# A change to a kernel

A Trainium2 kernel in raw Bass. Each change is traced through the code before it is run; then its result is given, and at the end why.

## The inputs

From the reference program:

~~~python
D_MODEL = 1024
BATCH = 1
SEQ = 1024
DEPTH = 1
DEC_BATCH = 8
DEC_SEQ = 1
PAST_LEN = 4096
PAGE_SIZE = 128
ATTN_WIDTH = D_MODEL // 2
POOL_WIDTH = D_MODEL - ATTN_WIDTH
N_HEADS = 8
HEAD_DIM = ATTN_WIDTH // N_HEADS
POOL_WINDOWS = (2, 4, 8, 16)
N_POOL_GROUPS = len(POOL_WINDOWS)
POOL_GROUP_DIM = POOL_WIDTH // N_POOL_GROUPS
POOL_STATE_LEN = max(POOL_WINDOWS) - 1
D_FF = -(-8 * D_MODEL // 768) * 256
IN_COLS = 3 * ATTN_WIDTH + N_HEADS + POOL_WIDTH
QBLOCK = 128
DEEPNORM_ALPHA = (2.0 * DEPTH) ** 0.25
DEEPNORM_BETA = (8.0 * DEPTH) ** -0.25
LN_EPS = 1e-5
NEG_INF = -1e30
kernel_name = "hymba_fox_poolformer_deepnorm_step"
~~~

The reference program's inputs, by name, type and shape:

~~~text
x_prompt: float32 [1, 1024, 1024]
x_sample: float32 [8, 1, 1024]
cache_k: float32 [1, 320, 128, 8, 64]
cache_v: float32 [1, 320, 128, 8, 64]
cache_logf: float32 [1, 320, 128, 8]
state_pool: float32 [1, 8, 15, 512]
page_table: int32 [8, 32]
w_in: float32 [1, 1024, 2056]
b_f: float32 [1, 8]
w_pool: float32 [1, 4, 128, 128]
pool_scale: float32 [1, 512]
w_o: float32 [1, 1024, 1024]
ln1_g: float32 [1, 1024]
ln1_b: float32 [1, 1024]
w_gate: float32 [1, 1024, 2816]
w_up: float32 [1, 1024, 2816]
w_down: float32 [1, 2816, 1024]
ln2_g: float32 [1, 1024]
ln2_b: float32 [1, 1024]
~~~

## The kernel

This version passes the check below. Parts that the changes do not touch are left out, as marked.

~~~python
from contextlib import ExitStack
import numpy as np
import concourse.bass as bass
from concourse import mybir
F32 = mybir.dt.float32
F32R = mybir.dt.float32r
I32 = mybir.dt.int32
U32 = mybir.dt.uint32
ALU = mybir.AluOpType
ACT = mybir.ActivationFunctionType
AX = mybir.AxisListType
P = 128
D = 1024
KC = D // P
ROWS = 1024
RT = ROWS // P
# ... lines 17 to 20 left out
PAIRS = H // 2
STEPS = 2 * RT
GROUPS = 4
# ... lines 24 to 28 left out
NKP = NPAGE // KP
KS = 3
KE = 4
NE = 3
EARLY = NE * NKP
# ... lines 34 to 41 left out
NWT = 3 * PAIRS + GROUPS
WS = 3
# ... lines 44 to 49 left out
TILES = list(range(3 * PAIRS)) + [3 * PAIRS + g for g in reversed(range(GROUPS))]
CATORDER = (0, 1, 2, 7, 6, 5, 3, 4)
SLOTS = PAIRS * STEPS
def product_steps():
    share = [RT + 4 - s % RT for s in range(STEPS) for _ in range(2)]
    chunks, last = {}, {}
    for p in range(PAIRS):
        positions = range(3 * p + 3, 3 * p + 6) if p + 1 < PAIRS else range(3 * PAIRS, NWT)
# ... lines 58 to 66 left out
CHUNKS, LASTSLOT = product_steps()
ENTRY = {n + WS: x for n, x in LASTSLOT.items() if n + WS < NWT}
# ... lines 69 to 98 left out
LATE = NB * NKP - EARLY
# ... lines 100 to 103 left out
ESLOTS = [x for x in range(8, 48) if x % STEPS not in (0, 1, 11, 12, 13)]
EMUL = tuple(ESLOTS[n * len(ESLOTS) // EARLY] for n in range(EARLY))
ERED = tuple(x + 1 for x in EMUL)
# ... lines 107 to 152 left out
def build(nc, t):
    ctx = ExitStack()
    with ctx:
# ... lines 156 to 159 left out
        XH = sb("XH", [P, KC, XW], F32R)
        XL = sb("XL", [P, KC, XW], F32R)
        WR = sb("WR", [P, WS, D])
        WH = sb("WH", [P, WS, D], F32R)
        WL = sb("WL", [P, WS, D], F32R)
        R2 = sb("R2", [P, 6, D], F32R)
        ACC = sb("ACC", [P, RT, D])
        AR = sb("AR", [P, 10 * D + 16])
# ... lines 168 to 210 left out
        S = PSM[:, 0:2, :].rearrange("p a n -> p (a n)")
        def third(n, m):
            return PSM[:, TBANKS[(3 * n + m) % 3], 0:TH]
        def tile_slot(n):
            return (n + 2) % WS
# ... lines 216 to 229 left out
        def raw_weight(e):
            return (e + 2) % WS
        def weight_slot(kind, f):
            if kind == "D":
                return (WH[:, 2, :], WL[:, 2, :]) if f % 2 == 0 else (R2[:, 4, :], R2[:, 5, :])
            n = "GU".index(kind)
            return WH[:, n, :], WL[:, n, :]
        def weight_source(kind, f):
            return t["ffn"][f, "GUD".index(kind)]
# ... lines 239 to 250 left out
        VST = AR[:, 8 * D:9 * D]
        KN = AR[:, 9 * D:10 * D]
        VN = [ACC[:, 5, :], AR[:, 7 * D:8 * D]]
        QX = ACC[:, 6, :]
        KX = [ACC[:, 7, :], ACC[:, 4, :]]
# ... lines 256 to 260 left out
        scanmask = VN[1]
        cum = PR[:].rearrange("p t h -> p (t h)")[:, 0:P]
        SST = sc[:, 0:NWT * NB].rearrange("p (j b) -> p j b", b=NB)
        KE_SLOTS = [ACC[:, 2, :], ACC[:, 3, :], WR[:, 2, :], WR[:, 1, :]]
        EARLY_SCORES = [PR[:], PDN[:].rearrange("p a q n -> p (a q n)").rearrange("p (t h) -> p t h", h=H)]
        WIN_AT = (8 * D + 8, 9 * D + 16)
        SN = AR[0:NB, 2 * D:2 * D + NWT * P]
# ... lines 268 to 280 left out
        def raw_product(n, m):
            kind, p = n % 3, n // 3
            dst = ACC[:, TILES[n] - 3 * PAIRS + GROUPS, :] if n >= 3 * PAIRS else (QX, KX[p % 2], VST)[kind]
            return dst[:, m * TH:min((m + 1) * TH, ROWS)]
# ... lines 285 to 304 left out
        order, torder = ["F"], ["F", ("kn", 0)]
        for x, p, s in slots():
            order += [("s", x)] if x < SLOTS else []
            torder += [("g", x - 4)] if x in (4, 5) else []
            torder += [("vn", p)] if s == 1 and p < PAIRS else []
            torder += [("ct", p - 1)] if s == 2 and p >= 1 else []
            torder += [("kn", p + 1)] if s == 11 and p + 1 < PAIRS else []
# ... lines 312 to 314 left out
        T = numbered(torder + [("ct", PAIRS - 1), ("sn", 0), ("sn", 1), "un"] + [("x1", i) for i in range(RT)])
# ... lines 316 to 319 left out
        def raw_slot(e):
            return e % WS if e < KC + 2 * WS else 0
# ... lines 322 to 325 left out
        xswf_ld, small_ld, raw_ld = sem("xswf_ld"), sem("small_ld"), [sem(f"raw_ld{n}") for n in range(WS)]
# ... lines 327 to 329 left out
        s_full, s_free, pt_full, pt_free, o_full, o_free = (
            sem(n) for n in ("s_full", "s_free", "pt_full", "pt_free", "o_full", "o_free"))
        tb_full, tb_free = sem("tb_full"), sem("tb_free")
# ... lines 333 to 339 left out
        kn_st, vn_st, e_done, inv_done = sem("kn_st"), sem("vn_st"), sem("e_done"), sem("inv_done")
        pads, u_win, u_tail, d_done = sem("pads"), sem("u_win"), sem("u_tail"), sem("d_done")
# ... lines 342 to 348 left out
        ffn_ld = [sem(f"ffn_ld{n}") for n in range(WS)]
# ... lines 350 to 369 left out
        def _(sp):
# ... lines 371 to 379 left out
            for dst, src in ((xs_raw, t["xsT"]), (wf_raw, t["wf"])):
                sp.dma_start(dst, src).then_inc(xswf_ld, 16)
            def entry(e):
                if e >= WS:
                    before = max(n for n in range(e) if raw_slot(n) == raw_slot(e))
                    sp.wait_ge(ent_lo, before + 1)
                if e == 1 or e > KC:
                    src = t["w_in"][TILES[0 if e == 1 else e - KC]]
                else:
                    src = t["xT"][:, max(0, e - 1), :]
                sp.dma_start(WR[:, raw_slot(e), :], src).then_inc(raw_ld[raw_slot(e)], 16)
            def row_bias(p, hh):
                sp.dma_start(NF[hh], negF_d[2 * p + hh:2 * p + hh + 1, :].to_broadcast([P, ROWS])).then_inc(nf_ld[hh], 16)
            for e in range(WS):
                entry(e)
            for dst, src in ((bfc[:], t["bf"]), (scanmask, t["scanmask"]), (cum, t["cum"]),
                             (ident[:], t["ident"]), (causal, t["causal"]), (psc[:], t["pscale"]),
                             (gumask[:], t["gumask"]), (page[:], t["page"]), (LNEW[:], t["newmask"]), (blkmask[:], t["blkmask"])):
                sp.dma_start(dst, src).then_inc(small_ld, 16)
            def query_weights(p):
                if p == 0:
                    sp.wait_ge(ent_lo, KC + WS + 1)
                elif p == 1:
                    sp.wait_ge(ent_lo, KC + 2 * WS)
# ... lines 404 to 420 left out
            for e in range(WS, KC + 2 * WS):
# ... lines 422 to 426 left out
            entry(KC + 2 * WS)
            query_weights(1)
            sp.wait_ge(cons_hi, 2)
            for dst, src in ((RC, t["rcnt"]), (SEL, t["sel"])):
                sp.dma_start(dst, src).then_inc(mix_ld, 16)
            query_weights(2)
            query_weights(3)
            for x, p, s in slots():
                if x == 6:
                    sp.wait_ge(tb_full, T["g", 1] + 1)
# ... lines 437 to 445 left out
                for n in range(2 * WS + 1, NWT):
                    if ENTRY[n - 1] + 2 == x:
# ... lines 448 to 454 left out
                for n in range(KE, EARLY):
                    if ERED[n - KE] == x:
# ... lines 457 to 461 left out
                if x == ERED[-1] + 1:
                    early_scores(NE - 1)
                    sp.wait_ge(k_mul, EARLY)
# ... lines 465 to 469 left out
            def keys(n):
                if n >= KS:
                    pages(EARLY + n, KR, n % KS, t["cache_k"], k_ld, k_red, EARLY + n - KS + 1)
                else:
                    pages(EARLY + n, KR, n, t["cache_k"], k_ld)
            def weight_tile(e):
                kind, f, _ = WORDER[e]
                if e >= WS:
                    sp.wait_ge(ffn_lo, e - WS + 1)
                sp.dma_start(WR[:, raw_weight(e), :], weight_source(kind, f)).then_inc(ffn_ld[raw_weight(e)], 16)
            sp.wait_ge(ent_lo, KC + NWT)
            sp.wait_ge(k_red, EARLY)
# ... lines 482 to 485 left out
            for i in range(HRT):
                if i == 2:
                    sp.wait_ge(tb_full, T["ct", PAIRS - 1] + 1)
                    sp.wait_ge(vn_st, 16 * PAIRS)
# ... lines 490 to 494 left out
            sp.wait_ge(tb_free, T["un"] + 1)
# ... lines 496 to 533 left out
            for u in range(LAST):
                b, o = divmod(u, WIN)
                for e in range(WS, len(WORDER)):
                    if WORDER[e - WS][2] + 3 == u:
# ... lines 538 to 549 left out
                if u == FACTORS1 + 1:
                    sp.wait_ge(e_g1, 1)
                    sp.dma_start(svec, t["ln1_b"].to_broadcast([NB, D])).then_inc(e_ld, 16)
                for n in range(TS, len(STREAM)):
                    if SUNIT[STREAM[n - TS]] + 1 == u:
                        stream_tile(n)
                if u == LNVEC2:
                    sp.wait_ge(ffn_lo, len(WORDER))
                    sp.dma_start(LG2, t["ln2_g"].to_broadcast([P, D])).then_inc(ln2_ld, 16)
                    sp.dma_start(LB2, t["ln2_b"].to_broadcast([P, D])).then_inc(ln2_ld, 16)
                if u == TSTART:
                    sp.wait_ge(e_x1, 1)
                    sp.dma_start(svec, t["ln2_g"].to_broadcast([NB, D])).then_inc(e_vec_ld, 16)
                if u == SAMPLE2 + 3:
                    sp.wait_ge(e_g1, 2)
                    sp.dma_start(svec, t["ln2_b"].to_broadcast([NB, D])).then_inc(e_vec_ld, 16)
                if b >= NB:
                    continue
                for n in range(KS, LATE):
                    if u == KRED[n - KS] + 1:
                        keys(n)
                for c in range(2, NCH + 2):
                    n = b * NCH + c
                    if o == VLOAD[c - 2] and n < NB * NCH:
                        pages(n, VR, n % 2, t["cache_v"], v_ld, v_used, n - 1)
                for n in range(NE + 1, NB):
                    if u == Q_LOAD[n - NE - 1]:
                        queries(n)
                if o == SUBTRACT + 2 and b + 1 < NE:
                    sp.wait_ge(m_sub, 2 * b + 2)
                    sp.dma_start(sc, SC_d[b + 1]).then_inc(sc_ld, 16)
                if o == G_LOAD and b + 2 < NB:
                    sp.wait_ge(m_max, b + 2)
                    sp.dma_start(GB[:].rearrange("p t h -> p (t h)"), G_d[b + 2]).then_inc(gb_ld, 16)
            sp.wait_ge(e_y, 1)
            sp.dma_start(t["y_s"], xs2).then_inc(e_st, 16)
            for i in range(RT):
                if i + 1 < RT:
                    sp.wait_ge(n2_b, i + 1)
                else:
                    sp.wait_ge(n2_last, 1)
                sp.dma_start(t["y_p"][i * P:(i + 1) * P, :], ACC[:, i, :]).then_inc(y_st, 16)
            sp.wait_ge(y_st, 16 * RT)
            sp.wait_ge(e_st, 16)
            sp.wait_ge(misc_st, 16 * 4)
            sp.wait_ge(sn_st, 16 * 3)
            sp.wait_ge(kn_st, 16 * PAIRS)
            sp.wait_ge(vn_st, 16 * PAIRS)
        @block.gpsimd
        def _(pool):
            link = Chain(pool, pool_chain)
            for tile, value in ((ones, 1.0), (PN, 0.0)):
                pool.memset(tile[:], value).then_inc(consts, 1)
            pool.memset(eps[:], EPS).then_inc(consts, 1)
            pool.dma_start(page_row[:], t["page_row"]).then_inc(idx_ld, 16)
            pool.wait_ge(idx_ld, 16)
            for m in range(2):
                pool.indirect_dma_start(LF[:, m, :], None, t["logf"],
                                        bass.IndirectOffsetOnAxis(ap=page_row[:, m:m + 1].bitcast(U32), axis=0)
                                        ).then_inc(logf_ld, 16)
            pool.dma_start(t["p_s"][:, 0:STATE - 1, :], t["state3"][:, 1:STATE, :]).then_inc(misc_st, 16)
            pool.wait_ge(f_done, 2)
            pool.dma_start(negF_d, fnf[:, 0:ROWS]).then_inc(negF_st, 16)
# ... lines 613 to 623 stand in the diff
                    pool.wait_ge(ke_ld[n % KE], 16 * KP * (n // KE + 1))
                    keys = KE_SLOTS[n % KE]
                else:
                    m = n - EARLY
                    pool.wait_ge(k_ld[m % KS], 16 * KP * (m // KS + 1))
                    keys = KR[m % KS]
                if c == 0:
                    pool.wait_ge(qb_ld, 16 * (b + 1))
# ... lines 632 to 647 stand in the diff
                    pool.wait_ge(conv_lo, 6 * (p + 1) + 3)
                for n in range(2 * WS, NWT):
                    if ENTRY[n] + 2 == x and x < ESLOTS[-1]:
                        pool.wait_ge(ent_lo, KC + n + 1)
                for n in range(EARLY):
                    if EMUL[n] == x:
                        multiply(n)
            pool.wait_ge(kn_st, 16 * PAIRS)
            for at in WIN_AT:
                pool.memset(AR[:, at - 8:at], 0.0).then_inc(pads, 1)
            pool.wait_ge(pads, 2)
            for g in reversed(range(GROUPS)):
                n = NWT - 1 - g
                pool.wait_ge(pt_free, 3 * n + 3)
                if g + 1 < GROUPS:
                    pool.wait_ge(s_full, U["w", g + 1] + 1)
                u = ACC[:, GROUPS + g, :]
                pool.tensor_copy(UT[:, g, 0:STATE], u[:, ROWS - STATE:]).then_inc(u_tail, 1)
                at = WIN_AT[0]
                link(pool.tensor_copy(AR[:, at:at + 1], u[:, 0:1]))
                ins = pool.tensor_tensor(AR[:, at + 1:at + ROWS], u[:, 1:], u[:, 0:ROWS - 1], ALU.add)
                for n in range(1, g + 1):
                    link(ins)
                    src, dst = WIN_AT[(n + 1) % 2], WIN_AT[n % 2]
                    ins = pool.tensor_tensor(AR[:, dst:dst + ROWS], AR[:, src:src + ROWS],
                                             AR[:, src - 2 ** n:src + ROWS - 2 ** n], ALU.add)
                ins.then_inc(u_win, 1)
            pool.wait_ge(tb_free, T["un"] + 1)
            pool.dma_start(t["p_p"], UN).then_inc(misc_st, 16)
            pool.wait_ge(tb_free, T["sn", 1] + 1)
            qkv = SN[:, 0:3 * PAIRS * P].rearrange("b (p c n) -> b c p n", p=PAIRS, c=3)
            for c, dst in ((1, t["k_s"]), (2, t["v_s"])):
                pool.dma_start(dst.rearrange("b (p n) -> b p n", p=PAIRS), qkv[:, c]).then_inc(sn_st, 16)
            pool.dma_start(t["p_s"][:, STATE - 1, :], SN[:, 3 * PAIRS * P:]).then_inc(sn_st, 16)
            def rest(e):
                kind, f, _ = WORDER[e]
                hi, lo = weight_slot(kind, f)
                pool.wait_ge(ffn_hi, e + 1)
                pool.tensor_tensor(lo, WR[:, raw_weight(e), :], hi.bitcast(F32), ALU.subtract).then_inc(ffn_lo, 1)
            pool.wait_ge(sc_st, 16 * NE)
            for tile, value in ((PND, 0.0), (PD, 1.0)):
                pool.memset(tile, value).then_inc(consts, 1)
            for e in range(2):
                rest(e)
            pool.wait_ge(n1_b, RT)
            pool.memset(VS, 0.0).then_inc(vs_zero, 1)
            for u in range(UNITS):
                for e in range(2, len(WORDER)):
                    if WORDER[e][2] + 1 == u:
                        rest(e)
                if u in KMUL:
                    multiply(EARLY + KMUL.index(u))
            for i in range(RT - 1):
                pool.wait_ge(n2_y, i + 1)
                if i == 0:
                    pool.wait_ge(ln2_ld, 32)
                pool.tensor_tensor(ACC[:, i, :], ACC[:, i, :], LB2, ALU.add).then_inc(n2_b, 1)
        @block.scalar
        def _(act):
            def entry_hi(e):
                act.wait_ge(raw_ld[raw_slot(e)], raw_count(e))
                if e == 1 or e > KC:
                    n = 0 if e == 1 else e - KC
                    if n >= WS:
                        act.wait_ge(pt_full, 3 * (n - WS) + 3)
                    dst = WH[:, tile_slot(n), :]
                else:
                    dst = XH[:, max(0, e - 1), 0:ROWS]
                act.copy(dst, WR[:, raw_slot(e), :]).then_inc(ent_hi, 1)
            def keep(n, m):
                act.wait_ge(pt_full, 3 * n + m + 1)
                if n == 0:
                    act.wait_ge(small_lo, 2)
                elif 3 <= n < 3 * PAIRS:
                    kind, p = n % 3, n // 3
                    if kind == 0:
                        act.wait_ge(conv_lo, 6 * (p - 1) + 4)
                    elif kind == 2:
                        act.wait_ge(tb_full, T["vn", p - 1] + 1)
                    elif p >= 2:
                        act.wait_ge(conv_lo, 6 * (p - 2) + 6)
                        act.wait_ge(tb_full, T["kn", p - 2] + 1)
                elif n >= 3 * PAIRS:
                    g = TILES[n] - 3 * PAIRS
                    if g == 0:
                        act.wait_ge(tb_full, T["kn", PAIRS - 1] + 1)
                    act.wait_ge(conv_lo, 6 * (PAIRS - 1) + (6 if g == 0 else 4) if g in (0, 2) else 6 * (PAIRS - 1))
                    if g == 1:
                        act.wait_ge(ob_full, O["pv", SLOTS - STEPS - 1] + 1)
                        act.wait_ge(vn_st, 16 * (PAIRS - 1))
                if m < 2:
                    act.copy(raw_product(n, m), third(n, m)).then_inc(pt_free, 1)
                else:
                    act.copy(SST[:, TILES[n], :], third(n, m)[:, LASTW:])
                    act.copy(raw_product(n, m), third(n, m)[:, 0:LASTW]).then_inc(pt_free, 1)
            def query_hi(p, hh):
                a = slice(64 * hh, 64 * hh + 64)
                act.wait_ge(pt_free, 9 * p + 3)
                if p >= 1:
                    act.wait_ge(s_full, U["s", STEPS * (p - 1) + RT * hh + RT - 1] + 1)
                act.copy(R2[a, 3 * hh, :], QX[a, :]).then_inc(conv_hi, 1)
            def key_hi(p, hh, n):
                a, b = slice(64 * hh, 64 * hh + 64), slice(64 - 64 * hh, 128 - 64 * hh)
                act.wait_ge(pt_free, 9 * p + 6)
# ... lines 752 to 762 stand in the diff
                    act.wait_ge(g_st, 16 * NB)
                elif p == 2:
                    act.wait_ge(k_red, EARLY)
                act.copy(ACC[:, p, :], TB).then_inc(tb_free, 1)
            def output_hi(m):
                act.wait_ge(wo_ld, 16 * (m + 1))
                if m == 0:
                    act.wait_ge(pt_full, 3 * (NWT - 1))
                elif m < 3:
                    act.wait_ge(pt_full, 3 * NWT)
                    act.wait_ge(s_full, U["s", SLOTS - 1] + 1)
                else:
                    act.wait_ge(o_full, OINDEX[(HRT - 1, 0) if m == 3 else (RT - 1, 1)] + 1)
                hi = (WH[:, 0:2, :], R2[:, 0:2, :], R2[:, 4:6, :], WH[:, 0:2, :], R2[:, 0:2, :])[m]
                act.copy(hi, WR[:, 0:2, :]).then_inc(wo_hi, 1)
            def cat_rows_hi(half, k):
                act.wait_ge(pt_full, 3 * NWT)
                if k < PAIRS:
                    act.wait_ge(tb_free, T["ct", k] + 1)
                else:
                    act.wait_ge(s_free, U["w", k - GROUPS] + 1)
                hc = slice(half * HALF, (half + 1) * HALF)
                act.copy(XH[:, k, hc], ACC[:, k, hc]).then_inc(cat_hi, 1)
            act.wait_ge(xswf_ld, 32)
            act.copy(XH[:, :, ROWS:], xs_raw.rearrange("p (k n) -> p k n", k=KC)).then_inc(small_hi, 1)
            act.copy(wfH[:].rearrange("p k n -> p (k n)"), wf_raw).then_inc(small_hi, 1)
            for e in range(KC + WS):
                entry_hi(e)
            act.wait_ge(small_ld, 16 * 10)
            act.copy(identR[:], ident[:]).then_inc(cons_hi, 1)
            act.copy(causalR[:], causal).then_inc(cons_hi, 1)
            for m in range(3):
                keep(0, m)
            act.wait_ge(f_z, 1)
            act.activation(fb, fa, ACT.Exp, scale=-1.0).then_inc(f_t, 1)
            query_hi(0, 0)
            act.wait_ge(f_u, 1)
            act.activation(fa, fnf, ACT.Ln).then_inc(f_l, 1)
            for m in range(3):
                keep(1, m)
            key_hi(0, 0, 0)
            key_hi(0, 0, 1)
            query_hi(0, 1)
            key_hi(0, 1, 0)
            key_hi(0, 1, 1)
            entry_hi(KC + WS)
            for m in range(3):
                keep(2, m)
            key_rows(0)
            entry_hi(KC + WS + 1)
            entry_hi(KC + WS + 2)
            for x, p, s in slots():
                if x < SLOTS:
                    w = (x % RT + 1) * P
                    act.wait_ge(s_free, U["s", x] + 1)
                    act.activation(L[x % 2][:, 0:w], L[x % 2][:, 0:w], ACT.Exp, scale=-1.0,
                                   bias=negm[:, x % 2:x % 2 + 1], accum_out=rsum[:, x % 2:x % 2 + 1]
# ... lines 820 to 825 stand in the diff
                    for n, m, k in CHUNKS[p, 2 * s]:
                        if k == KC - 1:
                            keep(n, m)
                v = x - 1
                if 0 <= v < SLOTS and v % 2:
                    w = (v % RT + 1) * P
                    act.wait_ge(tb_full, T["t", v] + 1)
                    if v >= 2:
                        act.wait_ge(ob_full, O["pv", v - 2] + 1)
                    act.copy(PT[1][:, 0:w], TB[:, 0:w]).then_inc(tb_free, 1)
                if x < SLOTS:
                    for n, m, k in CHUNKS[p, 2 * s + 1]:
                        if k == KC - 1:
                            keep(n, m)
                if s == 10 and p + 1 < PAIRS:
                    query_hi(p + 1, 0)
                if s in (11, 12) and p + 1 < PAIRS:
                    key_hi(p + 1, 0, s - 11)
                if s == 15 and p + 1 < PAIRS:
                    query_hi(p + 1, 1)
                if s == 0 and 1 <= p < PAIRS:
                    key_hi(p, 1, 0)
                    key_hi(p, 1, 1)
                for n in range(2 * WS, NWT):
                    if ENTRY[n] == x:
                        entry_hi(KC + n)
                if x == SLOTS - 3:
                    output_hi(0)
            for k in CATORDER[:3]:
                cat_rows_hi(0, k)
            keep_pair(PAIRS - 1)
            for k in CATORDER[3:]:
                cat_rows_hi(0, k)
            output_hi(1)
            for k in CATORDER:
                cat_rows_hi(1, k)
            output_hi(2)
            def tile_hi(e):
                kind, f, _ = WORDER[e]
                act.wait_ge(ffn_ld[raw_weight(e)], 16 * (e // WS + 1))
                if e < 2:
                    act.wait_ge(o_full, OINDEX[RT - 1, 3] + 1)
                if kind == "G" and f >= 1:
                    act.wait_ge(g_full, f)
                elif kind == "U" and f >= 1:
                    act.wait_ge(u_full, f)
                elif kind == "D" and f < 2:
                    act.wait_ge(o_full, len(OUTPUT))
                elif kind == "D":
                    act.wait_ge(d_full, 2 * RT * (f // 2))
                act.copy(weight_slot(kind, f)[0], WR[:, raw_weight(e), :]).then_inc(ffn_hi, 1)
            def row_root(i):
                act.wait_ge(n1_var, i + 1)
                act.activation(sd[:, i, 0:1], sd[:, i, 1:2], ACT.Sqrt).then_inc(n1_sd, 1)
            def rows_hi(v):
                act.wait_ge(tb_full, T["x1", v] + 1)
                act.copy(XH[:, :, v * P:(v + 1) * P], TB.rearrange("p (k n) -> p k n", k=KC)).then_inc(x1_hi, 1)
            def rows_alpha(v):
                act.wait_ge(x1_hi, v + 1)
                act.mul(ACC[:, v, :], ACC[:, v, :], ALPHA).then_inc(n1_alpha, 1)
            for n in range(len(OUTPUT)):
                if n == HRT:
                    output_hi(3)
                if n in ROWEND:
# ... lines 890 to 978 left out
        def _(pe):
# ... lines 980 to 983 left out
            def claim_tb(n):
                if n >= 1:
                    pe.wait_ge(tb_free, n)
# ... lines 987 to 1007 left out
            def turn(src, n=RT):
                for i in range(n):
                    ins = pe.transpose(TB[:, i * P:(i + 1) * P], src(i), ident[:])
# ... lines 1011 to 1032 left out
            claim_tb(T["kn", 0])
# ... lines 1034 to 1052 left out
            def weighted_values(v):
# ... lines 1054 to 1056 left out
                pe.wait_ge(tb_free, T["t", v] + 1)
                pe.wait_ge(tb_free, T["vn", p] + 1)
                for kt in range(i + 1):
                    ins = pe.matmul(ob[:, 0:HD], PT[v % 2][:, kt * P:(kt + 1) * P],
                                    VN[p % 2][:, kt * P + hh * HD:kt * P + hh * HD + HD],
                                    start=(kt == 0), stop=(kt == i))
                ins.then_inc(ob_full, 1)
            def turn_pair(p):
                claim_tb(T["ct", p])
# ... lines 1066 to 1084 left out
            for x, p, s in slots():
# ... lines 1086 to 1095 left out
                if x in (4, 5):
                    pe.wait_ge(ob_free, O["c"] + 1)
                    claim_tb(T["g", x - 4])
                    turn(lambda h: LS[:, x - 4, h * P:(h + 1) * P]).then_inc(tb_full, 1)
                if s == 1 and p < PAIRS:
                    claim_tb(T["vn", p])
# ... lines 1102 to 1105 left out
                if s == 11 and p + 1 < PAIRS:
                    claim_tb(T["kn", p + 1])
# ... lines 1108 to 1113 left out
                if 0 <= v < SLOTS:
                    claim_tb(T["t", v])
# ... lines 1116 to 1124 left out
            def turn_sample(m):
                pe.wait_ge(pt_free, 3 * NWT)
                claim_tb(T["sn", m])
# ... lines 1128 to 1138 left out
            claim_tb(T["un"])
# ... lines 1140 to 1150 left out
            def rows_turn(v):
                claim_tb(T["x1", v])
# ... lines 1153 to 1186 left out
            def first_unit(u):
# ... lines 1188 to 1191 left out
                if n == 0:
                    pe.wait_ge(tb_free, T["x1", HRT * (half + 1) - 1] + 1)
# ... lines 1194 to 1204 left out
            def product_unit(kind, f, k):
                hi, lo = weight_slot(kind, f)
                bank, x = (0, 2)["GU".index(kind)], (XH, XL)
# ... lines 1208 to 1262 left out
            def decode(u):
# ... lines 1264 to 1268 left out
                elif o in VALUES:
                    c = VALUES.index(o)
# ... lines 1271 to 1317 left out
            def sample(u):
                if u in SUMS:
                    sample_sum(SUMS.index(u))
# ... lines 1321 to 1346 left out
        def _(dve):
            link = Chain(dve, dve_chain)
            def entry_lo(e):
                dve.wait_ge(ent_hi, e + 1)
                if e == 1 or e > KC:
                    n = 0 if e == 1 else e - KC
                    hi, lo = WH[:, tile_slot(n), :], WL[:, tile_slot(n), :]
                else:
                    hi, lo = (part[:, max(0, e - 1), 0:ROWS] for part in (XH, XL))
                dve.tensor_tensor(lo, WR[:, raw_slot(e), :], hi.bitcast(F32), ALU.subtract).then_inc(ent_lo, 1)
            def query_lo(p, hh):
                a, b = slice(64 * hh, 64 * hh + 64), slice(64 - 64 * hh, 128 - 64 * hh)
                dve.wait_ge(conv_hi, 6 * p + 3 * hh + 1)
                dve.tensor_tensor(R2[b, 3 * hh, :], QX[a, :], R2[a, 3 * hh, :].bitcast(F32), ALU.subtract
                                  ).then_inc(conv_lo, 1)
            def key_lo(p, hh, n):
                a, b = slice(64 * hh, 64 * hh + 64), slice(64 - 64 * hh, 128 - 64 * hh)
                dve.wait_ge(conv_hi, 6 * p + 3 * hh + 2)
                dve.tensor_tensor(R2[(a, b)[n], 3 * hh + 2, :], KX[p % 2][a, :], R2[a, 3 * hh + 1, :].bitcast(F32),
                                  ALU.subtract).then_inc(conv_lo, 1)
            def reduce_keys(n):
                b, c = divmod(n, NKP)
                dve.wait_ge(k_mul, n + 1)
                if n < EARLY:
                    if c == 0 and b >= 2:
                        dve.wait_ge(sc_st, 16 * (b - 1))
                    keys, out = KE_SLOTS[n % KE], EARLY_SCORES[b % 2]
                else:
                    if n == EARLY:
                        dve.wait_ge(sn_st, 16 * 3)
                    if n == (NB - 1) * NKP:
                        dve.wait_ge(m_sub, 2 * NE)
                    keys, out = KR[(n - EARLY) % KS], scores_of(b)
                dve.tensor_reduce(out[:, c * KP:(c + 1) * KP, :].rearrange("p j h -> p (j h)"),
                                  keys.rearrange("p (a n) -> p a n", n=HD), AX.X, ALU.add).then_inc(k_red, 1)
# ... lines 1382 to 1397 left out
                for r in range(2):
                    raw = WR[:, r, :].rearrange("p (k n) -> p k n", n=OCW)
                    ins = dve.tensor_tensor(lo[r], raw, hi[r].bitcast(F32), ALU.subtract)
                ins.then_inc(wo_lo, 1)
            def cat_rows_lo(half, r):
                k = CATORDER[r]
                hc = slice(half * HALF, (half + 1) * HALF)
                dve.wait_ge(cat_hi, half * KC + r + 1)
                dve.tensor_tensor(XL[:, k, hc], ACC[:, k, hc], XH[:, k, hc].bitcast(F32), ALU.subtract
                                  ).then_inc(cat_lo, 1)
            def keep_sample(m):
                dve.wait_ge(tb_full, T["sn", m] + 1)
                dve.tensor_copy(SN[:, m * D:(m + 1) * D], TB[0:NB, :]).then_inc(tb_free, 1)
            dve.wait_ge(small_hi, 2)
            dve.tensor_tensor(XL[:, :, ROWS:], xs_raw.rearrange("p (k n) -> p k n", k=KC), XH[:, :, ROWS:].bitcast(F32),
                              ALU.subtract).then_inc(small_lo, 1)
            dve.tensor_tensor(wfL[:].rearrange("p k n -> p (k n)"), wf_raw,
                              wfH[:].rearrange("p k n -> p (k n)").bitcast(F32), ALU.subtract).then_inc(small_lo, 1)
            for e in range(KC + WS):
                entry_lo(e)
            dve.wait_ge(small_ld, 16 * 10)
            link(dve.memset(fone, 1.0))
            dve.wait_ge(s_full, U["F"] + 1)
            dve.wait_ge(tb_full, T["F"] + 1)
            for m, bank in enumerate((0, 1, 4)):
                ins = dve.tensor_scalar(fz[:, m * TH:(m + 1) * TH], PSM[0:H, bank, 0:TH], bfc[:], None, ALU.add)
                ins.then_inc(tb_free if m == 2 else s_free if m == 1 else dve_chain, 1)
            link.n += 1
            dve.wait_ge(dve_chain, link.n)
            dve.wait_ge(s_free, 1)
            dve.wait_ge(tb_free, 1)
            dve.scalar_tensor_tensor(out=fa, in0=fz, scalar=-1.0, in1=fz, op0=ALU.mult, op1=ALU.max).then_inc(f_z, 1)
            dve.wait_ge(f_t, 1)
            dve.tensor_scalar(fnf, fb, 1.0, None, ALU.add).then_inc(f_u, 1)
            query_lo(0, 0)
            dve.wait_ge(f_l, 1)
            link(dve.tensor_scalar(fnf, fnf, -1.0, None, ALU.add))
            link(dve.tensor_tensor(fnf, fb, fnf, ALU.subtract))
            link(dve.tensor_tensor(fa, fa, fnf, ALU.add))
            link(dve.tensor_single_scalar(fz, fz, 0.0, ALU.min))
            dve.tensor_tensor(fz, fz, fa, ALU.subtract).then_inc(f_done, 1)
            dve.wait_ge(f_done, 1)
            link(dve.tensor_tensor_scan(fnf[:, 0:ROWS], fone, fz[:, 0:ROWS], 0.0, ALU.mult, ALU.subtract))
            dve.tensor_scalar(fnf[:, 0:ROWS], fnf[:, 0:ROWS], 1.0 / SCALE, None, ALU.mult).then_inc(f_done, 1)
            key_lo(0, 0, 0)
            key_lo(0, 0, 1)
            dve.wait_ge(ob_full, O["ft"] + 1)
            dve.wait_ge(small_lo, 2)
            link(dve.tensor_copy(f_rows.rearrange("p i h -> p (i h)"), OB[:, 0:RT * H]))
            dve.tensor_copy(f_new[:], OB[0:NB, RT * H:(RT + 1) * H]).then_inc(ob_free, 1)
            query_lo(0, 1)
            key_lo(0, 1, 0)
            key_lo(0, 1, 1)
            for n in range(WS):
                entry_lo(KC + WS + n)
            for x, p, s in slots():
                if x < SLOTS:
                    hh, i = s // RT, s % RT
                    w = (i + 1) * P
                    dve.wait_ge(s_full, U["s", x] + 1)
                    if i == 0:
                        dve.wait_ge(nf_ld[hh], 16 * (p + 1))
                    if x >= 2:
# ... lines 1461 to 1466 stand in the diff
                if x in (3, 5):
                    m = (x - 3) // 2
                    dve.wait_ge(ob_full, O["q", m] + 1)
                    dve.tensor_copy(QB[0:NB, 2 * m * P:(2 * m + 2) * P], OB[0:NB, 0:2 * P]).then_inc(ob_free, 1)
                if x == 2:
                    dve.wait_ge(suf_scan, 2)
                    dve.wait_ge(ob_full, O["c"] + 1)
                    for m in range(2):
                        ls = LS[:, m, :].rearrange("p (h k) -> p h k", h=H)
                        tot = OB[:, m * H:(m + 1) * H].rearrange("p (h o) -> p h o", o=1).to_broadcast([P, H, P])
                        ins = dve.tensor_tensor(ls, tot, ls, ALU.subtract)
                    ins.then_inc(ob_free, 1)
                if x in (4, 5):
                    m = x - 4
                    dve.wait_ge(tb_full, T["g", m] + 1)
                    dve.tensor_copy(GT[:, m, :].rearrange("p (r h) -> p r h", h=H),
                                    TB.rearrange("p (h r) -> p r h", h=H)).then_inc(tb_free, 1)
                if s == 1 and p < PAIRS:
                    dve.wait_ge(tb_full, T["vn", p] + 1)
                    if p >= 2:
                        dve.wait_ge(vn_st, 16 * (p - 1))
                    dve.tensor_copy(VN[p % 2], TB).then_inc(tb_free, 1)
                v = x - 1
                if 0 <= v < SLOTS:
                    if v % 2 == 0:
                        w = (v % RT + 1) * P
                        dve.wait_ge(tb_full, T["t", v] + 1)
                        if v >= 2:
                            dve.wait_ge(ob_full, O["pv", v - 2] + 1)
                        dve.tensor_copy(PT[0][:, 0:w], TB[:, 0:w]).then_inc(tb_free, 1)
                    dve.wait_ge(e_done, v + 1)
# ... lines 1498 to 1503 stand in the diff
                if v >= 0:
                    q, r = divmod(v, STEPS)
                    hh, i = r // RT, r % RT
                    dve.wait_ge(ob_full, O["pv", v] + 1)
                    dve.wait_ge(inv_done, v + 1)
                    if r == 0 and q >= 1:
                        dve.wait_ge(tb_full, T["ct", q - 1] + 1)
                    dve.tensor_scalar(AO[:, i * P + hh * HD:i * P + hh * HD + HD], OB[:, 0:HD],
                                      rinv[:, v % 2:v % 2 + 1], None, ALU.mult).then_inc(ob_free, 1)
                if x < 2:
                    dve.wait_ge(logf_ld, 32)
# ... lines 1515 to 1535 stand in the diff
                    output_lo(0)
            def output(n):
                i, c = OUTPUT[n]
                dve.wait_ge(o_full, n + 1)
                cols = slice(c * OCW, (c + 1) * OCW)
                dve.scalar_tensor_tensor(out=ACC[:, i, cols], in0=(XR if i < HRT else ACC)[:, i, cols], scalar=ALPHA,
                                         in1=output_bank(n), op0=ALU.mult, op1=ALU.add).then_inc(o_free, 1)
            def statistics(i, rows, src, done):
                for half in range(2):
                    ins = dve.bn_stats(st[0:rows, half, :], src[:, half * HALF:(half + 1) * HALF])
                link(ins)
                link(dve.bn_aggr(mv[0:rows, i, :], st[0:rows, :, :].rearrange("p a n -> p (a n)")))
                dve.tensor_scalar(sd[0:rows, i, 1:2], mv[0:rows, i, 1:2], EPS, None, ALU.add).then_inc(done, 1)
            def inverse(i, rows, done):
                link(dve.reciprocal(rs[0:rows, i, 0:1], sd[0:rows, i, 0:1]))
                dve.scalar_tensor_tensor(out=rs[0:rows, i, 1:2], in0=mv[0:rows, i, 0:1], scalar=-1.0,
                                         in1=rs[0:rows, i, 0:1], op0=ALU.mult, op1=ALU.mult).then_inc(done, 1)
            def half_statistics(i, half):
                return dve.bn_stats(st[:, half, :], ACC[:, i, half * HALF:(half + 1) * HALF])
            def row_scale(i):
                link(dve.bn_aggr(mv[:, i, :], st[:].rearrange("p a n -> p (a n)")))
                dve.tensor_scalar(sd[:, i, 1:2], mv[:, i, 1:2], EPS, None, ALU.add).then_inc(n1_var, 1)
                if i == 0:
                    dve.wait_ge(ln1_ld, 32)
                link(dve.scalar_tensor_tensor(out=ACC[:, i, :], in0=ACC[:, i, :], scalar=mv[:, i, 0:1], in1=LG,
                                              op0=ALU.subtract, op1=ALU.mult))
            def row_shift(i):
                dve.wait_ge(n1_sd, i + 1)
                dve.reciprocal(rs[:, i, 0:1], sd[:, i, 0:1]).then_inc(n1_rs, 1)
                dve.wait_ge(n1_rs, i + 1)
                dve.scalar_tensor_tensor(out=ACC[:, i, :], in0=ACC[:, i, :], scalar=rs[:, i, 0:1], in1=LB,
                                         op0=ALU.mult, op1=ALU.add).then_inc(n1_b, 1)
            def rows_lo(v):
                cols = slice(v * P, (v + 1) * P)
                dve.wait_ge(x1_hi, v + 1)
                dve.tensor_tensor(XL[:, :, cols], TB.rearrange("p (k n) -> p k n", k=KC),
                                  XH[:, :, cols].bitcast(F32), ALU.subtract).then_inc(tb_free, 1)
            def row_maximum(b):
                score = scores_of(b)
                if b < NE:
                    dve.wait_ge(sc_ld, 16 * (b + 1))
                else:
                    dve.wait_ge(k_red, b * NKP + NKP)
                dve.wait_ge(gb_ld, b * 16 + 16)
                link(dve.scalar_tensor_tensor(out=score, in0=score, scalar=SCALE, in1=GB[:], op0=ALU.mult, op1=ALU.add))
                link(dve.tensor_reduce(mxp[:], score.rearrange("p t h -> p h t"), AX.X, ALU.max))
                dve.tensor_tensor(mxp[0:NB, :], mxp[0:NB, :], LNEW[:, bass.ds(b, 1), :].rearrange("p o h -> p (o h)"),
                                  ALU.max).then_inc(m_max, 1)
            def head_maximum(b):
                dve.wait_ge(m_t, b + 1)
                link(dve.tensor_reduce(gm[:], PSM[0:H, 6, 0:P], AX.X, ALU.max))
                dve.tensor_scalar(dg[:], ident[0:H, 0:H], gm[:], None, ALU.mult).then_inc(m_dg, 1)
            us = SST[:, 3 * PAIRS:, :]
            def sample_columns():
                dve.wait_ge(ob_full, O["sw"] + 1)
                for g in range(GROUPS):
                    ins = dve.tensor_scalar(CS[:, GROUPS + g, :], OB[:, g * NB:(g + 1) * NB], psc[:, g:g + 1], None,
                                            ALU.mult)
                ins.then_inc(ob_free, 1)
            def sample_inputs():
                dve.wait_ge(tb_free, T["sn", 1] + 1)
                qkv = SN[:, 0:3 * PAIRS * P].rearrange("b (p c n) -> b c p n", p=PAIRS, c=3)
                link(dve.tensor_tensor(PROD.rearrange("b (p n) -> b p n", p=PAIRS), qkv[:, 0], qkv[:, 1], ALU.mult))
                link(dve.tensor_reduce(snew[:], PROD.rearrange("b (h n) -> b h n", h=H), AX.X, ALU.add))
# ... lines 1600 to 1615 left out
            dve.wait_ge(tb_full, T["un"] + 1)
            dve.wait_ge(k_red, EARLY)
            dve.tensor_copy(UN, TB[0:STATE, 0:AW]).then_inc(tb_free, 1)
# ... lines 1619 to 1671 left out
            def sum_probabilities(b):
                dve.wait_ge(m_exp, b * 2 + 2)
                link(dve.tensor_reduce(psum_row[:], PR[:].rearrange("p t h -> p h t"), AX.X, ALU.add))
                for dst, src, rows in ((PD, psum_row, P), (PND, PN, NB)):
                    dve.tensor_copy(dst[0:rows, :, 0:H], src[0:rows, :].rearrange("p (o h) -> p o h", o=1
# ... lines 1677 to 1706 left out
            def decode(u):
# ... lines 1708 to 1725 left out
                if u in KRED:
                    reduce_keys(EARLY + KRED.index(u))
# ... lines 1728 to 1836 left out
def kernel(x_prompt, x_sample, cache_k, cache_v, cache_logf, state_pool, page_table, w_in, b_f, w_pool, pool_scale,
# ... lines 1838 to 1855 left out
        for n, (kind, g, r) in enumerate(STREAM):
# ... lines 1857 to 1888 left out
    ins = {
        "xT": chunked(x.T), "xsT": chunked(xs.T).reshape(P, -1), "x": x, "xs": xs,
        "w_in": tiles(pair_order, P), "wf": chunked(wf).reshape(P, -1), "bf": arr["b_f"].reshape(H, 1),
        "w_pool": arr["w_pool"][0].transpose(1, 0, 2), "pscale": arr["pool_scale"].reshape(GROUPS, P).T,
# ... lines 1893 to 1897 left out
        "page": table.reshape(1, -1), "page_row": table.reshape(2, P).T,
# ... lines 1899 to 1904 left out
    outs = {"y_p": (ROWS, D), "y_s": (NB, D), "k_p": (ROWS, AW), "v_p": (ROWS, AW), "f_p": (ROWS, H), "p_p": (STATE, AW),
# ... lines 1906 to 1915 left out
    return (r["y_p"].reshape(1, ROWS, D), r["y_s"].reshape(NB, 1, D),
            r["k_p"].reshape(1, 1, ROWS, H, HD), r["v_p"].reshape(1, 1, ROWS, H, HD), r["f_p"].reshape(1, 1, ROWS, H),
            r["p_p"].reshape(1, 1, STATE, AW), r["k_s"].reshape(1, NB, 1, H, HD), r["v_s"].reshape(1, NB, 1, H, HD),
            r["f_s"].reshape(1, NB, 1, H), r["p_s"].reshape(1, NB, STATE, AW))
~~~

## The check

Each version is built for the chip and then run in the instruction-level simulator with its race detector on. The run must end, and the outputs must be finite and agree with the reference within bounds. A version can fail by a data race, a semaphore race, a deadlock, NaN or inf, wrong values, a read of memory that it has not written, or a refusal by the build. The simulator fills memory that was never written with NaN and refuses most reads of bytes that still belong to an earlier tile. The race detector takes semaphore waits and drains, with what follows from them, as order. Queue order serves between TensorE's matmuls and transposes, except in the row-tile case below; on another engine it does not order a compute instruction's write after an earlier compute instruction's read, whatever the distance. It also counts as data races, when nothing orders them, two engines on one PSUM bank and 32-partition quadrant, reads included; two matmuls from different row tiles of one tiling mode into one bank and quadrant; and two Pool instructions in which different Q7 cores both read or both write the same 16 partitions, the cores being counted from each operand's start partition. A wait on an engine's compute instruction covers its earlier compute instructions. Most reads of SBUF or PSUM bytes last written under another tensor's name are refused, padding included.

## Change 1, to the kernel above

~~~diff
--- before.py
+++ after.py
@@ -613,11 +613,6 @@
             pool.wait_ge(ob_free, O["ft"] + 1)
             pool.dma_start(t["f_p"].rearrange("(i p) h -> p i h", p=P), f_rows).then_inc(misc_st, 16)
             pool.dma_start(t["f_s"], f_new[:]).then_inc(misc_st, 16)
-            def store_rows(kind, p):
-                pool.wait_ge(tb_free, T[kind, p] + 1)
-                src, dst, stored = (KN, t["k_p"], kn_st) if kind == "kn" else (VN[p % 2], t["v_p"], vn_st)
-                pool.dma_start(dst[:, p * P:(p + 1) * P].rearrange("(i q) n -> q i n", q=P),
-                               src.rearrange("q (i n) -> q i n", i=RT)).then_inc(stored, 16)
             def multiply(n):
                 b, c = divmod(n, NKP)
                 if n < EARLY:
@@ -632,16 +627,11 @@
                 keys = keys.rearrange("p (j n) -> p j n", j=KP)
                 pool.tensor_tensor(keys, keys, QB[:].rearrange("p (o n) -> p o n", o=1).to_broadcast([P, KP, AW]),
                                    ALU.mult).then_inc(k_mul, 1)
-            store_rows("kn", 0)
             for x, p, s in slots():
                 if x == 6:
                     pool.wait_ge(tb_free, T["g", 1] + 1)
                     for b in range(NB):
                         pool.dma_start(G_d[b], GT[:, b // 4, (b % 4) * NPAGE * H:(b % 4 + 1) * NPAGE * H]).then_inc(g_st, 16)
-                if s == 3 and p < PAIRS:
-                    store_rows("vn", p)
-                if s == 13 and p + 1 < PAIRS:
-                    store_rows("kn", p + 1)
                 if s == 2 and 1 <= p < PAIRS - 1:
                     pool.wait_ge(conv_lo, 6 * p + 6)
                 if s == 14 and p + 1 < PAIRS - 1:
@@ -752,11 +742,17 @@
                 if p >= 1:
                     act.wait_ge(s_full, U["s", STEPS * (p - 1) + RT * hh + RT - 1] + 1)
                 act.copy(R2[(a, b)[n], 3 * hh + 1, :], KX[p % 2][a, :]).then_inc(conv_hi, 1)
+            def store_rows(kind, p):
+                act.wait_ge(tb_free, T[kind, p] + 1)
+                src, dst, stored = (KN, t["k_p"], kn_st) if kind == "kn" else (VN[p % 2], t["v_p"], vn_st)
+                act.dma_start(dst[:, p * P:(p + 1) * P].rearrange("(i q) n -> q i n", q=P),
+                              src.rearrange("q (i n) -> q i n", i=RT)).then_inc(stored, 16)
             def key_rows(p):
                 act.wait_ge(tb_full, T["kn", p] + 1)
                 if p >= 1:
                     act.wait_ge(kn_st, 16 * p)
                 act.copy(KN, TB).then_inc(tb_free, 1)
+                store_rows("kn", p)
             def keep_pair(p):
                 act.wait_ge(tb_full, T["ct", p] + 1)
                 if p == 0:
@@ -820,6 +816,8 @@
                                    ).then_inc(e_done, 1)
                 if s == 2 and p >= 1:
                     keep_pair(p - 1)
+                if s == 3 and p < PAIRS:
+                    store_rows("vn", p)
                 if s == 11 and p + 1 < PAIRS:
                     key_rows(p + 1)
                 if x < SLOTS:
@@ -1461,6 +1459,18 @@
                         dve.wait_ge(tb_full, T["t", x - 2] + 1)
                     dve.tensor_tensor_reduce(L[x % 2][:, 0:w], S[:, 0:w], NF[hh][:, 0:w], -SCALE, 3e38,
                                              ALU.add, ALU.min, negm[:, x % 2:x % 2 + 1]).then_inc(s_free, 1)
+                if s == 11 and p + 1 < PAIRS:
+                    query_lo(p + 1, 0)
+                if s in (12, 13) and p + 1 < PAIRS:
+                    key_lo(p + 1, 0, s - 12)
+                if s == 0 and 1 <= p < PAIRS:
+                    query_lo(p, 1)
+                if s == 1 and 1 <= p < PAIRS:
+                    key_lo(p, 1, 0)
+                    key_lo(p, 1, 1)
+                for n in range(2 * WS, NWT):
+                    if ENTRY[n] + 1 == x:
+                        entry_lo(KC + n)
                 for n in range(EARLY):
                     if ERED[n] == x and EMUL.index(EMUL[n]) == n:
                         reduce_keys(n)
@@ -1498,6 +1508,9 @@
                     if v >= 2:
                         dve.wait_ge(ob_free, O["pv", v - 2] + 1)
                     dve.reciprocal(rinv[:, v % 2:v % 2 + 1], rsum[:, v % 2:v % 2 + 1]).then_inc(inv_done, 1)
+                for n in range(EARLY):
+                    if ERED[n] == x and EMUL.index(EMUL[n]) != n:
+                        reduce_keys(n)
                 if x in MIXSLOT:
                     mixer_output(MIXSLOT[x])
                 v = x - 2
@@ -1515,21 +1528,6 @@
                     link(dve.tensor_tensor_scan(LS[:, x, :], scanmask, LF[:, x, :], 0.0, ALU.mult, ALU.add))
                     dve.tensor_copy(suftot[:, x, :], LS[:, x, :].rearrange("p (h k) -> p h k", h=H)[:, :, P - 1]
                                     ).then_inc(suf_scan, 1)
-                if s == 11 and p + 1 < PAIRS:
-                    query_lo(p + 1, 0)
-                if s in (12, 13) and p + 1 < PAIRS:
-                    key_lo(p + 1, 0, s - 12)
-                if s == 0 and 1 <= p < PAIRS:
-                    query_lo(p, 1)
-                if s == 1 and 1 <= p < PAIRS:
-                    key_lo(p, 1, 0)
-                    key_lo(p, 1, 1)
-                for n in range(2 * WS, NWT):
-                    if ENTRY[n] + 1 == x:
-                        entry_lo(KC + n)
-                for n in range(EARLY):
-                    if ERED[n] == x and EMUL.index(EMUL[n]) != n:
-                        reduce_keys(n)
                 if x + 1 in MIXSLOT:
                     mixer_input(MIXSLOT[x + 1])
                 if x == SLOTS - 2:
~~~

### Trace

1. Hunks in diff order.
 - Pool: `store_rows` is deleted (reads KN and `VN[p % 2]`, waits `tb_free`, increments `kn_st`/`vn_st`).
 - Pool: its three call sites go: kn 0 before the slots, vn p at s == 3, kn p+1 at s == 13.
 - ACT: `store_rows` is defined there, and `key_rows` ends with `store_rows("kn", p)`.
 - ACT slots: `store_rows("vn", p)` at s == 3.
 - DVE slots: `query_lo`, `key_lo` and `entry_lo` (R2, WL, `conv_lo`, `ent_lo`) move from late in the slot to just after the `s_free` instruction.
 - DVE: the second `reduce_keys` loop moves to after `inv_done`; the old copies go.

2. New DMAs on ACT. A plain copy SBUF to DRAM with no cast and no transpose may be issued from ACT (the Trainium skill, DMA page). KN: `act.copy(KN, TB).then_inc(tb_free, 1)`, then `act.wait_ge(tb_free, T[kind, p] + 1)`, so the copy has finished before the DMA. The next overwrite has `act.wait_ge(kn_st, 16 * p)`: at p = 1 one store is issued and the value is 16; at p = 3 three are issued and it is 48. Each wait is for all issued so far, so it is exact.

3. VN on ACT. DVE copies VN[p % 2] at s == 1 and increments `tb_free`; ACT waits at s == 3, two slots later. Does ACT block something DVE needs at s == 1? The vn transpose needs VST, kept in the previous pair, and earlier TB claims freed in earlier slots. No cycle. Reuse: `dve.wait_ge(vn_st, 16 * (p - 1))` at p = 2 asks for 16 while store 1 (x = 19) may also be in flight. The skill warns that two DMAs sharing a semaphore can fill such a count from a mixture. The old Pool issue had the same two possibly in flight; how the detector treats that on an ACT queue is not settled by the printed lines. This stays an open, lesser suspicion.

4. DVE moves. At s == 11, `query_lo(p+1, 0)` waits for ACT's conversion at the end of s == 10; `key_lo` at 12 and 13 waits for ACT at 11; `query_lo(p, 1)` at s == 0 waits for ACT at s == 15; `key_lo(p, 1, ...)` at s == 1 waits for ACT at s == 0. `entry_lo` at ENTRY + 1 waits for `entry_hi` at ENTRY. Could ACT's previous slot need this DVE slot's later work? Its odd PT copy in slot x-1 needs `tb_full` of t(x-2) and `ob_full` of pv(x-4); the DVE work for those is in slots x-1 and x-2 or earlier. The order of increments within `conv_lo` and `ent_lo` is preserved. No cycle appears. The moved reductions still wait `k_mul`.

5. Waits that left Pool with the block. The old `store_rows("vn", 3)` ran at x = 51 and held Pool at `tb_free >= T["vn", 3] + 1`. After the slots Pool has `pool.wait_ge(kn_st, 16 * PAIRS)` and then `pool.memset(AR[:, at - 8:at], 0.0)` for `WIN_AT = (8 * D + 8, 9 * D + 16)`. The first memset writes AR columns 8D to 8D+8. `VST = AR[:, 8 * D:9 * D]`, so those are VST's first eight columns.

6. Who uses VST last? `raw_product` puts kind 2 into VST; n = 11 is pair 3's V tile, produced during pair 2. The vn transpose for pair 3 takes place at s == 1, p = 3, so x = 49. Its TensorE source line is left out, but `keep` guards the VST overwrite by `tb_full` of `T["vn", p - 1]`, which shows that this transpose reads VST.

7. Does something else hold Pool until x = 49? `kn_st` 64 needs the store issued by `key_rows(3)` at x = 32 + 11 = 43. Pool's `conv_lo` waits stop at p + 1 < PAIRS - 1 or p < PAIRS - 1. The `ent_lo` waits need `x < ESLOTS[-1]`, and ESLOTS ends below 48. `multiply` runs only for EMUL slots, also below 48; its `ke_ld` data and DVE reductions belong to those slots. The `g` wait at x = 6 is early. `pt_free` and `s_full` waits in the window loop come after the memsets. So no wait reaches the transpose at x = 49.

8. KN's pad, 9D+8 to 9D+16, is covered by `kn_st` 64. The VST pad is not: `kn_st` says nothing of vn 3. The store itself moved to ACT, but its `tb_free` wait no longer restrains Pool.

9. Weighing: the unordered Pool write against TensorE's read of VST holds on every schedule as a missing order, whether or not the zeros arrive early enough to spoil V. The `vn_st` sharing is only possible. The forecast is a data race on AR columns 8D to 8D+8.

Verdict before the run: it fails with a data race (chance of passing: 6 in 100).

### Result

The version failed with a data race.

~~~text
RaceCondition: Single-core race (core 0)
WRITE(AR) without proper synchronization with prior op WRITE(AR) which is Activation instruction #170, but this WRITE is only synchronized with Activation instructions through #168.
Prior Instruction I-8722 : ACT TensorCopy wait:S[tb_full]>=42 out=[dt.float32@AR_set+8192:[[10256, 128], [1, 344]]] in=[dt.float32@PSM_set+1024:[[4096, 128], [1, 344]]]  update:S[pt_free]++1
Current Instruction I-7954 :  PL Memset wait:S[kn_st]>=64 out=[dt.float32@AR_set+8192:[[10256, 128], [1, 8]]] mode=Const constant=0  update:S[pads]++1
~~~

## Trying a fix

Steps 5 to 8 found this. ACT #170 is `keep(11, 0)`, writing 344 VST columns from 8192; Pool's 8-column Memset, behind `kn_st` >= 64, reaches only #168. Pool must again wait for the last "vn" copy, which also covers the transpose's read. Only this memset lost its order.

~~~diff
--- before.py
+++ after.py
@@ -644,4 +644,5 @@
                         multiply(n)
             pool.wait_ge(kn_st, 16 * PAIRS)
+            pool.wait_ge(tb_free, T["vn", PAIRS - 1] + 1)
             for at in WIN_AT:
                 pool.memset(AR[:, at - 8:at], 0.0).then_inc(pads, 1)
~~~

DVE's copy of the last V transpose follows TensorE's read, which follows ACT's writes of VST, so the new wait orders both before the memset. It repeats the condition Pool met at x = 51, and DVE reaches it at x = 49 without the windows, so no deadlock is expected. The remaining risk is `vn_st`, where two stores from ACT may be in flight under one count; the same sharing passed from Pool. Chance of passing: 88 in 100.

The patched version passed the check.

The run confirms that the one wait removes the race; the patched version was not run on a chip. It cures the fault, and gives up only Pool's freedom to clear the pads before the last V copy. For the pad in VST that overlap was the fault; the pad in KN was already ordered by `kn_st` and merely waits along. The window copies after the memset also write VST's bytes. Their `pt_free` wait covers ACT's writes of the last V tile, and the new wait, which stands before them too, orders them after the transpose. On `vn_st`, the worry of step 3 and of the try about `dve.wait_ge(vn_st, 16 * (p - 1))` does not hold. Before it, `key_rows(p)` waits for every "kn" store issued so far, and the last of them was issued after "vn" store p - 2 on the same queue. Both stores spread over the same 16 engines, and on each engine a completion increment lands only after the earlier writes, so that "vn" store has already landed. The later `act.wait_ge(vn_st, 16 * (PAIRS - 1))` in `keep` has no such printed wait before it, while the last "vn" store may be in flight too; whether its count can be a mixture rests on left-out lines.

## Why change 1 failed

The rule comes from the check: overlapping accesses on two engines, at least one of them a write, need an order from semaphore waits or drains. The skill's overview likewise calls unsynchronised engine access a real hazard. Before the change, Pool's own `store_rows("vn", 3)` gave the order. A chip is exposed (not run): zeros before the transpose spoil V, and V written over the zeros spoils the window pad that later Pool adds read.

The trace in hindsight. Steps 5 to 8 decided it: the wait lost with the vn store, the bytes of VST's first eight columns, and no other Pool wait reaching x = 49. The trace paired the memset with TensorE's read; the checker reported the earlier ACT write of the same V tile, which step 6 mentions only as "produced during pair 2". Step 6 inferred the transpose's source from the guard in `keep`, its line being left out. The patched version passes with the ACT DMAs, the DVE moves and the `vn_st` wait of step 3 unchanged, which closes those for the checker. Step 3 left the DVE wait on `vn_st` open because it looked at that semaphore alone and missed the order that the `kn_st` waits supply. For a chip only the `vn_st` wait in `keep` stays open.

To carry over. When a DMA issue moves to another engine, list the waits that leave the old engine with it, and check each later write there, such as a memset reusing the buffer, for the order that those waits supplied.
